# A change to a kernel

A Trainium2 kernel in Tile. Each change is traced through the code before it is run; then its result is given, and at the end why.

## The inputs

From the reference program:

~~~python
D_MODEL = 2048
BATCH = 1
SEQ = 256
DEPTH = 1
GRID_W = 64
MIX_W = D_MODEL
RWKV_W = MIX_W // 2
ATTN_W = MIX_W - RWKV_W
HEAD_DIM = 64
RWKV_HEADS = RWKV_W // HEAD_DIM
ATTN_Q_HEADS = ATTN_W // HEAD_DIM
ATTN_KV_HEADS = 4
KV_GROUPS = ATTN_Q_HEADS // ATTN_KV_HEADS
KV_W = ATTN_KV_HEADS * HEAD_DIM
DECAY_LORA = 96
AAA_LORA = 96
GATE_LORA = 256
GN_EPS = 64e-5
ROPE_THETA = 10000.0
ROPE_AXIS_DIM = HEAD_DIM // 2
Q_BLOCK = 128
NORM_EPS = 1e-6
PEER_HEADS = 8
PEER_KEY_DIM = 256
PEER_HALF = PEER_KEY_DIM // 2
N_KEYS = 128
N_EXPERTS = N_KEYS * N_KEYS
PEER_TOPK = 16
PEER_CHUNK = 128
RWKV_SPLITS = (RWKV_W, 2 * RWKV_W, 3 * RWKV_W,
               3 * RWKV_W + DECAY_LORA, 3 * RWKV_W + 2 * DECAY_LORA,
               3 * RWKV_W + 2 * DECAY_LORA + AAA_LORA, 3 * RWKV_W + 2 * DECAY_LORA + 2 * AAA_LORA)
RWKV_COLS = 3 * RWKV_W + 2 * DECAY_LORA + 2 * AAA_LORA + GATE_LORA
IN_SPLITS = (RWKV_COLS, RWKV_COLS + ATTN_W, RWKV_COLS + ATTN_W + KV_W)
def setup_inputs(seed: int = 0) -> dict:
    key = jax.random.key(seed)
    ks = jax.random.split(key, 32)
    L, D, C = DEPTH, D_MODEL, RWKV_W
    nrm = lambda k, shape, scale: jax.random.normal(k, shape, jnp.float32) * scale
    return {
        "x": nrm(ks[0], (BATCH, SEQ, D), 1.0),
        "w_in": nrm(ks[1], (L, D, IN_COLS), D ** -0.5),
        "mu_prev": jax.random.uniform(ks[2], (L, RWKV_COLS), jnp.float32, 0.0, 0.5),
        "mu_next": jax.random.uniform(ks[3], (L, RWKV_COLS), jnp.float32, 0.0, 0.5),
        "w0": jax.random.uniform(ks[4], (L, 2, C), jnp.float32, -6.0, -1.0),
        "w2": nrm(ks[5], (L, 2, DECAY_LORA, C), 0.5 * DECAY_LORA ** -0.5),
        "a0": nrm(ks[6], (L, 2, C), 0.1),
        "a2": nrm(ks[7], (L, 2, AAA_LORA, C), AAA_LORA ** -0.5),
        "g2": nrm(ks[8], (L, GATE_LORA, C), GATE_LORA ** -0.5),
        "k_k": 0.85 + nrm(ks[9], (L, C), 0.05),
        "k_a": 1.0 + nrm(ks[10], (L, C), 0.05),
        "r_k": nrm(ks[11], (L, RWKV_HEADS, HEAD_DIM), 0.1),
        "lnx_w": 1.0 + nrm(ks[12], (L, C), 0.02),
        "lnx_b": nrm(ks[13], (L, C), 0.01),
        "q_norm_w": 1.0 + nrm(ks[14], (L, HEAD_DIM), 0.02),
        "k_norm_w": 1.0 + nrm(ks[15], (L, HEAD_DIM), 0.02),
        "w_out": nrm(ks[16], (L, MIX_W, D), MIX_W ** -0.5),
        "norm1_w": 1.0 + nrm(ks[17], (L, D), 0.02),
        "norm2_w": 1.0 + nrm(ks[18], (L, D), 0.02),
        "w_pq": nrm(ks[19], (L, D, PEER_HEADS * PEER_KEY_DIM), D ** -0.5),
        "sub_keys": nrm(ks[20], (L, PEER_HEADS, 2, N_KEYS, PEER_HALF), PEER_HALF ** -0.5),
        "u_tab": nrm(ks[21], (L, N_EXPERTS, D), D ** -0.5),
        "v_tab": nrm(ks[22], (L, N_EXPERTS, D), 0.1),
        "normf_w": 1.0 + nrm(ks[23], (D,), 0.02),
    }
def setup_inputs(seed=0):
    import zlib
    import numpy as np
    out = dict(_drawn_inputs(seed))
    spreads = {}
    factors = {'w2': 5.91,
     'a0': 3.881,
     'k_k': 13.094,
     'k_a': 2.672,
     'lnx_w': 32.976,
     'lnx_b': 59.427,
     'q_norm_w': 8.0,
     'k_norm_w': 8.0,
     'norm1_w': 3.825,
     'norm2_w': 34.085,
     'normf_w': 8.29}
    for name, (base, spread) in spreads.items():
        noise = np.random.default_rng([zlib.crc32(name.encode()), seed]).standard_normal(out[name].shape)
        drawn = base * np.exp(spread * noise) if base else spread * noise
        out[name] = __import__('jax').numpy.asarray(drawn.astype(out[name].dtype))
    for name, factor in factors.items():
        out[name] = (out[name] * factor).astype(out[name].dtype)
    return out
~~~

## The kernel

This version passes the check below. Parts that the changes do not touch are left out, as marked.

~~~python
import numpy as np
import concourse.bass as bass
import concourse.tile as tile
from concourse import mybir
F = mybir.dt.float32
R = mybir.dt.float32r
BF = mybir.dt.bfloat16
U32 = mybir.dt.uint32
I32 = mybir.dt.int32
AF = mybir.ActivationFunctionType
OP = mybir.AluOpType
AX = mybir.AxisListType
PSUM = bass.MemoryType.PSUM
DRAM = bass.MemoryType.DRAM
PRM = {}
_o = 0
for _n, _w in (("mp", 30), ("mn", 30), ("w0", 16), ("a0", 16), ("kk", 8), ("ka", 8), ("rk", 8),
# ... lines 18 to 21 left out
CST = {}
_o = 0
for _n, _w in (("ident", 128), ("ones", 128), ("bones", 128), ("ml", 64), ("mr", 64),
               ("md", 32), ("h01", 2), ("carry", 256), ("iota", 128)):
    CST[_n] = (_o, _w)
    _o += _w
NCST = _o
RAWB = 4
# ... lines 30 to 35 stand in the diff
    def put(n, v):
        o, w = CST[n]
        c[:, o:o + w] = v.reshape(128, w)
    p = np.arange(128)
    h, l = p // 64, p % 64
    j = np.arange(64)
    put("ident", np.eye(128))
    put("ones", np.ones((128, 128)))
    put("bones", (h[:, None] == h[None]).astype(float))
    put("ml", (l[:, None] < j[None]).astype(float))
    put("mr", (l[:, None] <= j[None]).astype(float))
    put("md", -(l[:, None] % 32 < np.arange(32)[None]).astype(float))
    put("h01", np.stack([l < 32, l >= 32], 1).astype(float))
    put("carry", np.tile((np.arange(256) % 64 != 0).astype(float), (128, 1)))
    rot = np.zeros((128, 128))
    for q in range(128):
        b = q % 32
        if b < 16:
            rot[q + 16, q] = -1.0
        else:
            rot[q - 16, q] = 1.0
    swp = np.zeros((128, 128))
    swp[p, (p + 64) % 128] = 1.0
# ... lines 59 to 65 left out
    return c, np.concatenate([rot, swp, np.cos(ang), np.sin(ang)], 1).astype(np.float32)
def layout(i):
# ... lines 68 to 102 left out
    l2 = np.concatenate([f("w2")[0], f("a2")[0]], 0).reshape(4, 96, 4, 256)
# ... lines 104 to 112 left out
def body(tc, a, out, dbg={}):
    nc = tc.nc
    V, S, G, T = nc.vector, nc.scalar, nc.gpsimd, nc.tensor
    open_pools = []
    def pool(name, bufs=1, space=None, side=None):
        kw = {k: v for k, v in (("space", space), ("side", side)) if v is not None}
        if space is None or space == PSUM:
            kw["reuse_waits"] = "tile"
        c = tc.tile_pool(name=name, bufs=bufs, **kw)
        p = c.__enter__()
        open_pools.append((p, c))
        return p
# ... lines 125 to 131 left out
    def mm(o, l, r, start=True, stop=True):
        T.matmul(o, l, r, start=start, stop=stop, skip_group_check=True)
    def act(o, i, f=AF.Copy, **kw):
        S.activation(o, i, f, **kw)
    def tt(e, o, x, y, op):
        e.tensor_tensor(o, x, y, op=op)
# ... lines 138 to 141 left out
    C = lambda n: cst[:, CST[n][0]:CST[n][0] + CST[n][1]]
    Pm = lambda n, j=0, w=1: prm[:, PRM[n][0] + j:PRM[n][0] + j + w]
    ident, ones, bones = C("ident"), C("ones"), C("bones")
# ... lines 145 to 148 left out
    hw0 = der[:, 30:46]
    V.tensor_scalar(hw0, Pm("w0", 0, 16), 0.5, None, op0=OP.mult)
    ha0 = der[:, 46:62]
    V.tensor_scalar(ha0, Pm("a0", 0, 16), 0.5, None, op0=OP.mult)
    ka1 = der[:, 62:70]
    V.tensor_scalar(ka1, Pm("ka", 0, 8), -1.0, 1.0, op0=OP.mult, op1=OP.add)
# ... lines 155 to 157 left out
    rstdb = const.tile([128, 256], F)
# ... lines 159 to 167 left out
    def rsqrt(pool_, o, x, n, scale, add, guard=None):
        w = pool_.tile([128, 4, n], F, name=f"rs{n}")
        v, y, q, h = (w[:, j] for j in range(4))
        V.tensor_scalar(v, x, scale, add, op0=OP.mult, op1=OP.add)
        V.tensor_scalar(h.bitcast(I32), v.bitcast(I32), 1, None, op0=OP.logical_shift_right)
# ... lines 173 to 184 left out
    ps = pool("ps", 1, PSUM)
    NB = {"pr": 2, "pt": 1, "pc": 3}
    def bank(tag="pr"):
        return ps.tile([128, 512], F, name=tag, bufs=NB[tag])
    def pj(w=256):
        return pp.tile([128, w], F, name="pj")
    two = lambda p: p.rearrange("p (a b) -> p a b", a=2)
    stp = pool("st2")
    todo, raws, hl = [], {}, {}
    at_ = {"load": 0, "split": 0, "use": 0}
    def load_piece():
        i = at_["load"]
        raws[i] = stp.tile([128, 8, 128], F, name="raw", bufs=RAWB)
        todo[i][0](raws[i])
        at_["load"] += 1
    def split_piece():
        i = at_["split"]
        raw = raws.pop(i)
        H = stp.tile([128, 8, 128], R, name="wH", bufs=AHEAD + 1)
        L = stp.tile([128, 8, 128], R, name="wL", bufs=AHEAD + 1)
        act(H, raw)
        tt(todo[i][2], L, raw, H.bitcast(F), OP.subtract)
        hl[i] = (H, L)
        at_["split"] += 1
    def go():
        i = at_["use"]
        while at_["load"] < min(len(todo), i + AHEAD + RAWB):
            if at_["load"] >= at_["split"] + RAWB:
                split_piece()
            load_piece()
        while at_["split"] < min(len(todo), i + AHEAD + 1):
            split_piece()
        todo[i][1](*hl.pop(i))
        at_["use"] += 1
    def from_rows(src):
        return lambda raw: nc.sync.dma_start(raw, src)
    tasks = []
    def step():
        for t in list(tasks):
            if next(t, StopIteration) is StopIteration:
                tasks.remove(t)
    xp, done, zs, sgl_, tl_ = {}, set(), {}, [], []
# ... lines 227 to 240 stand in the diff
        V.scalar_tensor_tensor(zs[:, 1:], z[:, :-1], Pm("mp", n), zs[:, 1:], op0=OP.mult, op1=OP.add)
        V.scalar_tensor_tensor(zs[:, :-1], z[:, 1:], Pm("mn", n), zs[:, :-1], op0=OP.mult, op1=OP.add)
    def ev_lora(n, p):
        if n == 24:
            tl_.append(wk.tile([128, 4, 256], F, name="tl"))
        t = tl_[0][:, n - 24] if n < 28 else sgl[:, n - 28]
        yield from shift(n, p, t)
# ... lines 248 to 256 stand in the diff
            zs[nm, u] = wk.tile([128, 2, 256], F, name="z" + nm, bufs=2)
# ... lines 258 to 271 stand in the diff
                for b in range(2):
                    s = slice(b * 128, (b + 1) * 128)
# ... lines 274 to 280 stand in the diff
    def out_attn(n):
        def use(H, L):
            p = pj()
            for k in range(8):
                mm3(p, H[:, k], L[:, k], yS[0][:, 8 + k, 0], yS[0][:, 8 + k, 1], k == 0, k == 7)
            tasks.append(add_out([(n, p)]))
        return from_rows(a["wout"][n, :, 8:16, :]), use, V
# ... lines 288 to 296 left out
    def out_scan(m):
        def use(H, L):
            o = []
            for i in range(2):
                p = pj()
                for k in range(4):
                    mm3(p, H[:, 4 * i + k], L[:, 4 * i + k], yS[0][:, k, 0], yS[0][:, k, 1], k == 0, k == 3)
                o.append((2 * m + i, p))
            tasks.append(add_out(o))
        return two_rows(m, 0), use, V
    sqs = {}
    def square_sum(n):
        for b in range(2):
            mm(pss[:, b:b + 1], sqs[n][:, b * 128:(b + 1) * 128], ones[:, 0:1], n + b == 3, n == 15)
    def late(m):
        def use(H, L):
            for i in range(2):
                n = 2 * m + i
                p = bank()[:, :256] if n % 2 else pj()
# ... lines 316 to 337 left out
    def query(n, c):
        def use(H, L):
# ... lines 340 to 363 left out
        w = skp.tile([128, 128], F, name="mr", bufs=2)
# ... lines 365 to 367 left out
    def up(i, j, c, eng):
        def use(H, L):
            if c == 0:
                upp[i, j] = bank() if j else pj(512)
# ... lines 372 to 378 left out
        return from_rows(a["u"][2 * i + j, :, c:c + 8, :]), use, eng
    pd = {}
    def down(g, dc, e0, eng):
        last = g == 15 and dc == 3
        def part(b, e0, H, L):
            aH, aL = aHL[g]
            t = slice(b * 128, (b + 1) * 128)
            for e in range(2):
                mm3(pd[0][b], aH[:, e0 + e, t], aL[:, e0 + e, t], H[:, e], L[:, e], e0 + e == 0, e0 + e == 7)
        def use(H, L):
            H, L = (t.rearrange("p (e a) b -> p e (a b)", e=2) for t in (H, L))
            if e0 == 0:
                pd[0] = [bank("pc") for _ in range(2)]
            if last and e0 == 4:
                pd[1] = H, L
                return
            for b in range(2):
                if last and e0 == 6:
                    part(b, 4, *pd[1])
                part(b, e0, H, L)
                if e0 == 6:
                    o = acc[:, b, dc * 512:(dc + 1) * 512]
                    tt(V, o, pd[0][b], o, OP.add)
# ... lines 402 to 414 stand in the diff
    todo += [out_scan(m) for m in range(8)]
    NO = len(todo)
    todo += [late(m) for m in range(8)]
    todo += [query(n, c) for n in range(16) for c in (0, 8)]
    ups = [(i, j, c) for i in range(64) for j in range(2) for c in (0, 8)]
    eng_of = lambda: V if len(todo) % 3 == 0 else G
    for r, (i, j, c) in enumerate(ups[:4 * NSB]):
        todo.append(up(i, j, c, V if 9 <= r < ROUTE + 68 else G))
    for g in range(16):
        for dc in range(4):
            for e0 in range(0, 8, 2):
                todo.append(down(g, dc, e0, eng_of()))
        for x in ups[4 * NSB + 16 * g:4 * NSB + 16 * g + 16]:
            todo.append(up(*x, eng_of()))
# ... lines 429 to 434 left out
    pro = pool("pro", side="right")
    xrs = [pro.tile([128, 4, 256], F, name=f"xr{c}") for c in range(4)]
    def tokens(c):
        for k in range(4):
            n = 4 * c + k
            act(xS[:, n, 0], xrs[c][:, k], AF.Copy, scale=Pm("n1", n))
            V.scalar_tensor_tensor(xS[:, n, 1], xrs[c][:, k], Pm("n1", n), xS[:, n, 0].bitcast(F),
                                   op0=OP.mult, op1=OP.subtract)
    def squares(c):
        sq = pro.tile([128, 4, 256], F, name="xq", bufs=2)
        act(sq, xrs[c], AF.Square)
# ... lines 446 to 460 stand in the diff
    rstd = const.tile([128, 2, 1], F)
# ... lines 462 to 470 stand in the diff
            mm(pss[:, b:b + 1], sms[c][:, b * 128:(b + 1) * 128], ones[:, 0:1], c + b == 0, c == 3)
    rsqrt(const, rstd[:, :, 0], pss, 2, 1.0 / 2048, 1e-6)
    go()
    psb = bank("pt")[:, :256]
    for b in range(2):
        T.transpose(psb[:, b * 128:(b + 1) * 128], rstd.to_broadcast([128, 2, 128])[:, b], ident)
    act(rstdb, psb)
    step()
# ... lines 479 to 486 stand in the diff
        p = bank(bt)[:, :8].rearrange("p (b i h) -> p b i h", b=2, i=2)
        for b in range(2):
            for i in range(2):
                mm(p[:, b, i], sq[:, i, b * 128:(b + 1) * 128], bones[:, 0:128:64], b + i == 0, True)
        rsqrt(pl, s1, p.rearrange("p b i h -> p (b i h)"), 8, scale, add, guard)
    def headspread(s2, s1, bt="pr"):
        p = two(bank(bt))
        for i in range(2):
            for b in range(2):
                T.transpose(p[:, i, b * 128:(b + 1) * 128],
                            s2[:, 4 * b + 2 * i:4 * b + 2 * i + 2].rearrange("p h n -> p (h n)"), ident)
        return p
    def widen(pl, s1, name, bufs=1):
        s2 = pl.tile([128, 8, 64], F, name=name, bufs=bufs)
        act(s2, s1[:, :, None].to_broadcast([128, 8, 64]))
        return s2
    D2 = [dr.tile([4, 128, 4, 8, 64], F, name=f"D{u}") for u in range(4)]
    DV = [dr.tile([4, 128, 4, 64], F, name=f"V{u}") for u in range(4)]
    own = [slice(0, 64), slice(64, 128)]
    oth = own[::-1]
    Ptp = [wk.tile([128, 4, 65], F, name=f"Pt{i}") for i in range(2)]
    for i in range(2):
        V.memset(Ptp[i][:, :, 0:1], 1.0)
    def rev(t, d):
        return t[:, ::-1] if d else t
    c4 = lambda t: t.rearrange("p (c n) -> p c n", n=64)
    bc4 = lambda n, s: C(n)[s, None, :].to_broadcast([C(n)[s].shape[0], 4, C(n).shape[1]])
    ALL = slice(0, 128)
    tri, pcs, kks, ksums, los = {}, {}, {}, {}, {}
    def heads_of(u):
        if u % 2 == 0:
            k = u // 2
            tri[k] = (ldp.tile([128, 32, 32], F, name="L21", bufs=2), ldp.tile([128, 32, 32], F, name="Ld"))
# ... lines 520 to 526 stand in the diff
        yield
# ... lines 528 to 537 stand in the diff
            while not ((9 + 2 * u,) in done and (u < 2 or ("P", u - 2) in done)):
# ... lines 539 to 633 stand in the diff
                V.scalar_tensor_tensor(ksum[:, i], ksum[:, i], rkh[:, 2 * u + i:2 * u + i + 1], zr[:, i],
                                       op0=OP.mult, op1=OP.mult)
            yield
            p = bank()
            mm(p, bones, ksum)
            tt(V, yb[:, 2 * u:2 * u + 2], two(p), zv, OP.mult)
            done.add(("P", u))
    f32 = lambda t: t.rearrange("p a b -> p (a b)")
    inv = {}
    def inverse(k):
        Ld = tri[k][1]
        tt(V, Ld, Ld, C("md")[:, :, None].to_broadcast([128, 32, 32]), OP.mult)
        yield
        Ts = hole(0, [128, 32, 32])
        V.transpose(f32(Ts), f32(Ld))
        yield
        tm = hole(2, [128, 1024])
        for r in range(1, 31):
            o = tm[:, :(31 - r) * r].rearrange("p (t c) -> p t c", c=r)
            tt(V, o, Ts[:, r + 1:, r:r + 1].to_broadcast([128, 31 - r, r]),
               Ts[:, r:r + 1, :r].to_broadcast([128, 31 - r, r]), OP.mult)
# ... lines 655 to 663 left out
    def merge(k):
        L21 = tri[k][0]
        T1, T2 = inv[k]
        for j, u in enumerate((2 * k, 2 * k + 1)):
            TT = hole(2, [128, 16, 64])
            g = slice(16 * j, 16 * j + 16)
            for x in range(2):
                act(TT[:, :, 32 * x:32 * x + 32], T2[:, :, g].rearrange("p t g -> p g t"), AF.Copy,
                    scale=C("h01")[:, x:x + 1])
            p = bank().rearrange("p (g n) -> p g n", n=32)
            for i in range(16):
                for h in range(2):
                    mm(p[64 * h + 32:64 * h + 64, i], L21[64 * h:64 * h + 32, 16 * j + i],
                       T1[64 * h:64 * h + 32, :, 16 * j + i])
            G1 = hole(4, [128, 16, 32])
            for h in range(2):
                s = slice(64 * h + 32, 64 * h + 64)
                act(G1[s], p[s])
            yield
            p = bank().rearrange("p (g n) -> p g n", n=32)
            for i in range(16):
                for h in range(2):
                    s = slice(64 * h + 32, 64 * h + 64)
                    mm(p[64 * h:64 * h + 32, i], G1[s, i], T2[s, :, 16 * j + i])
            for h in range(2):
                s = slice(64 * h, 64 * h + 32)
                act(TT[s, :, 32:64], p[s])
            for ch in range(4):
                nc.sync.dma_start(D2[u][:, :, ch, 7].rearrange("c p n -> p c n"), TT[:, 4 * ch:4 * ch + 4])
            yield
# ... lines 694 to 745 stand in the diff
                yield
            yield from qk_block(g, Pm("qn"))
            done.add(("qk", g))
    pes, pts, sms_, pys = {}, {}, {}, {}
    def scores(e):
        at2 = pools["at2"]
# ... lines 752 to 763 stand in the diff
        pes[e] = at2.tile([128, 2, 256], F, name="pe", bufs=2)
        for b in range(2):
            act(pes[e][:, b], p[:, b], AF.Exp, scale=0.125, bias=mx[:, b:b + 1],
                accum_out=sms_[g][:, b, hq:hq + 1])
    def turned(e):
        p = two(bank())
        pe = pes.pop(e)
        for sb in range(2):
            for b in range(2):
                T.transpose(p[:, sb, b * 128:(b + 1) * 128], pe[:, b, sb * 128:(sb + 1) * 128], ident)
        pts[e] = pools["at2"].tile([128, 2, 256], F, name="pt", bufs=2)
        act(pts[e], p)
    def values(e):
        g, hq = divmod(e, 4)
        if hq == 0:
            pys[g] = bank("pt").rearrange("p (b a n) -> p b a n", a=4, n=64)
# ... lines 780 to 794 stand in the diff
            if e > 1:
                values(e - 2)
            if 0 < e < 17:
                turned(e - 1)
            if e < 16:
                while ("qk", g) not in done:
                    yield
                scores(e)
            yield
    def attended():
        for g in range(4):
            while not (g in yA and yS):
                yield
            y = yA[g].rearrange("p b a n -> p b (a n)")
            p = two(bank())
            for j in range(2):
                for b in range(2):
                    T.transpose(p[:, j, b * 128:(b + 1) * 128], y[:, b, j * 128:(j + 1) * 128], ident)
            s = slice(8 + 2 * g, 10 + 2 * g)
            act(yS[0][:, s, 0], p)
            tt(V, yS[0][:, s, 1], p, yS[0][:, s, 0].bitcast(F), OP.subtract)
            yield
        done.add("A")
    QD = nc.scalar
    heads8 = [(j, ch, h) for j in range(2) for ch in range(4) for h in range(2)]
    p8 = lambda: bank("pc").rearrange("p (j c n) -> p j c n", j=2, c=4)
    def chunk_load(us, c):
        PK = [pools["ck"].tile([128, 4, 8, 64], F, name="PK", bufs=4) for _ in us]
        VV = pools["ck"].tile([128, 2, 4, 2, 64], F, name="VV", bufs=2)
        for j, u in enumerate(us):
            QD.dma_start(PK[j], D2[u][c])
            for h in range(2):
                QD.dma_start(VV[oth[h], j, :, h], DV[u][(c + h) % 4, oth[h]])
        return PK, VV
    def chain(k):
        us, Pc = (2 * k, 2 * k + 1), pcs[k]
        rwc = pools["rwc"]
        heads = heads8
        y = ldp.tile([128, 32, 32], F, name="L21", bufs=2)
        y = y.rearrange("p (j i a) b -> p j i (a b)", j=2, i=2).rearrange("p j i (c n) -> p j i c n", n=64)
        N = None
        nxt = chunk_load(us, 0)
        yield
        for c in range(4):
# ... lines 839 to 848 stand in the diff
                mm(pX[own[h], j, ch], PK[j][r, ch, h], VV[r, j, ch, h])
            X = rwc.tile([128, 2, 4, 64], F, name="X")
            act(X, pX)
            yield
            pY = p8()
            if c:
                for j, ch, h in heads:
                    mm(pY[own[h], j, ch], N[own[h], j, ch], PK[j][own[h], ch, 6], j + ch == 0, False)
            pU = p8()
            for j, ch, h in heads:
                mm(pU[own[h], j, ch], PK[j][own[h], ch, 7], X[own[h], j, ch])
            act(VV[own[0], :, :, 0], pU[own[0]], AF.Copy, scale=-1.0)
            V.tensor_scalar(VV[own[1], :, :, 1], pU[own[1]], -1.0, None, op0=OP.mult)
            yield
            if c < 3:
                pN = p8()
                for j, ch, h in heads:
                    mm(pN[own[h], j, ch], PK[j][:, ch, 4 + h], VV[:, j, ch, h])
                N2 = rwc.tile([128, 2, 4, 64], F, name="N", bufs=2)
                pcb = Pc[:, :, :, c:c + 1].to_broadcast([128, 2, 4, 64])
                if c:
# ... lines 870 to 875 stand in the diff
            if c < 2:
                act(yf, pY[:, :, 0:2])
                act(yw, pY[:, :, 2:4])
            else:
                tt(V, yf, pY[:, :, 0:2], yf, OP.add)
                tt(V, yw, pY[:, :, 2:4], yw, OP.add)
# ... lines 882 to 888 stand in the diff
        done.add(("C", k))
    def epilogue(u, y):
        rwc = pools["rwc"]
        j_ = u % 2
        g2 = rwc.tile([128, 2, 256], F, name=f"g2{j_}")
        nc.sync.dma_start(g2, a["g2"][u])
        p = bank("pc")
        mm(p, bones, y)
        V.scalar_tensor_tensor(y, two(p), -1.0 / 64, y, op0=OP.mult, op1=OP.add)
        q = rwc.tile([128, 2, 256], F, name="N", bufs=2)
        act(q, y, AF.Square)
        yield
        s1 = rwc.tile([128, 8], F, name=f"s1{j_}")
        headsum(rwc, q, s1, 1.0 / 64, 64e-5, bt="pc")
        s2 = widen(rwc, s1, "N", 2)
        yield
        tt(V, y, y, headspread(s2, s1, bt="pc"), OP.mult)
# ... lines 906 to 911 stand in the diff
                mm(p[:, i * 256:(i + 1) * 256], g2[:, k, i * 128:(i + 1) * 128], sgl[:, k], k == 0, k == 1)
        gt = rwc.tile([128, 2, 256], F, name=f"g2{j_}")
        act(gt, two(p))
        yield
        tt(V, y, y, yb[:, 2 * u:2 * u + 2], OP.add)
        tt(V, y, y, gt, OP.mult)
        s = slice(2 * u, 2 * u + 2)
        act(yS[0][:, s, 0], y)
        tt(V, yS[0][:, s, 1], y, yS[0][:, s, 0].bitcast(F), OP.subtract)
    def chains():
        for k in range(2):
            while not (("M", k) in done and "ck" in pools):
                yield
            yield from chain(k)
    x2T = []
    x2 = lambda n: x2T[n // 4][:, n % 4]
    yS = []
    def reorder():
# ... lines 930 to 936 stand in the diff
            yield
# ... lines 938 to 944 stand in the diff
        if i == NX and not yS:
            yS.append(actp.tile([128, 16, 2, 256], R, name="xy"))
        if NX <= i < NA:
            ok = "A" in done and bool(x2T)
# ... lines 949 to 956 stand in the diff
    close(pools["ck"], pools["rwc"], pools["at2"], at, ldp, yB)
    close(yp)
    accp = pool("accp", side="right")
    hhp = pool("hhp", side="right")
    hh = hhp.tile([128, 16, 2, 256], R, name="hh")
    tk = pool("tk", side="right")
    skp = pool("skp", side="right")
    s2p = pool("s2p", side="right")
    pss = bank("pc")
# ... lines 966 to 968 left out
    for m in range(8):
        go()
# ... lines 971 to 974 left out
    rb2 = const.tile([128, 256], F, name="rstdb")
# ... lines 976 to 978 left out
    def sums(h, b):
        v, w = val[:, b, 2 * h], val[:, b, 2 * h + 1]
        cd = cds[h, b] = tk.tile([128, 80], F, name="cd", bufs=3)
        act(cd[:, 0:16], w, AF.Identity, bias=v[:, 0:1])
        for i in range(1, 8):
            act(cd[:, 8 + 8 * i:16 + 8 * i], w[:, 0:8], AF.Identity, bias=v[:, i:i + 1])
        act(cd[:, 72:80], v[:, 8:16], AF.Identity, bias=w[:, 0:1])
    def second():
        for h, b in list(cds):
            w = tk.tile([128, 80], F, name="mr2", bufs=2)
# ... lines 989 to 1018 left out
    SX.append(actp.tile([128, 16, 2, 256], F, name="xy"))
    def turn(b, c):
# ... lines 1021 to 1030 left out
        V.tensor_reduce(gs, gt, axis=AX.X, op=OP.add)
# ... lines 1032 to 1036 left out
        V.tensor_scalar(row, bx, 3, None, op0=OP.logical_shift_right)
        V.tensor_scalar(col, bx, 7, None, op0=OP.bitwise_and)
        mx, i0, g8 = (tk.tile([128, 128], F, name=n) for n in ("mx", "i0", "g8"))
        act(mx, bx, AF.Relu, bias=shift[:, 0:1])
        act(i0, row, AF.Relu, bias=shift[:, 1:2])
        act(g8, row, AF.Abs, bias=shift[:, 1:2])
        act(g8, g8, AF.Relu, bias=shift[:, 2:3], scale=-8.0)
# ... lines 1044 to 1104 left out
    for _ in parts:
# ... lines 1106 to 1160 left out
        act(fo, fo, AF.Copy, scale=rf)
# ... lines 1162 to 1217 left out
    for g in range(16):
        nxt = ready(g + 1) if g < 15 else iter(())
# ... lines 1220 to 1227 left out
        for _ in nxt:
# ... lines 1229 to 1231 left out
        if g == 10:
            for c in range(4):
                nfb.append(sp[0].tile([128, 512], F, name="S"))
# ... lines 1235 to 1250 left out
~~~

## The check

Each version is built for the chip and then run in the instruction-level simulator with its race detector on. The run must end, and the outputs must be finite and agree with the reference within bounds. A version can fail by a data race, a semaphore race, a deadlock, NaN or inf, wrong values, a read of memory that it has not written, or a refusal by the build. The simulator fills memory that was never written with NaN and refuses most reads of bytes that still belong to an earlier tile. Tile gives a tile its slot at its first write; tiles of one tag take their slots in the order in which the code first writes them, while other ready work may be reordered; a deadlock over slots is found when the kernel is built.

## Change 1, to the kernel above

~~~diff
--- before.py
+++ after.py
@@ -30,6 +30,7 @@
 NSB = 26
 AHEAD = 3
 ROUTE = 21
+IRATE = (3, 4)
 EXPC = float(np.exp(-0.5))
 def constants():
     c = np.zeros((128, NCST), np.float32)
@@ -227,14 +228,14 @@
     def x_block(n, c, evict):
         def use(H, L):
             if c == 0:
-                xp[n] = pj()
+                xp[n] = bank()[:, :256] if n == 24 else pj()
             for k in range(8):
                 mm3(xp[n], H[:, k], L[:, k], xS[:, c + k, 0], xS[:, c + k, 1], c + k == 0, c + k == 15)
             if c:
                 tasks.append(evict(n, xp.pop(n)))
         return from_rows(a["win"][n, :, c:c + 8, :]), use, V
     def shift(n, p, zs):
-        z = wk.tile([128, 256], F, name="z", bufs=2)
+        z = pools.get("at2", wk).tile([128, 256], F, name="z", bufs=2)
         tt(V, z, p, rstdb, OP.mult)
         act(zs, z, AF.Identity, scale=c0[:, n:n + 1])
         yield
@@ -248,9 +249,12 @@
         yield
         if n < 26:
             act(t, t, AF.Tanh)
+        if n == 27:
+            done.add("tl")
         elif n > 27:
             act(t, t, AF.Tanh, scale=0.5)
             G.tensor_scalar(t, t, 0.5, 0.5, op0=OP.mult, op1=OP.add)
+            done.add(n)
     def ev_unit(n, p):
         nm, u, i = "rkv"[n // 8], n % 8 // 2, n % 2
         if i == 0:
@@ -258,14 +262,18 @@
         yield from shift(n, p, zs[nm, u][:, i])
         done.add((n,))
     def ev_attn(n, p):
-        tt(V, zA[:, (n - 30) // 2, n % 2], p, rstdb, OP.mult)
+        g = (n - 30) // 2
+        if g not in zA:
+            zA[g] = (at if g in (0, 4) else pools["at2"]).tile([128, 2, 256], F, name=f"zA{g}")
+        tt(V, zA[g][:, n % 2], p, rstdb, OP.mult)
         done.add((n,))
         yield
-    pv2 = []
+    pv2, vA, zA, pools = [], [], {}, {}
     def v_piece(c):
         def use(H, L):
             if c == 0:
                 pv2.extend(pj() for _ in range(2))
+                vA.append(at.tile([128, 2, 256], F, name="vA"))
             H, L = (t.rearrange("p (a b) n -> p a (b n)", b=2) for t in (H, L))
             for k in range(4):
                 kk_ = 4 * c + k
@@ -274,7 +282,7 @@
                     mm3(pv2[b], xS[:, kk_, 0, s], xS[:, kk_, 1, s], H[:, k], L[:, k], kk_ == 0, kk_ == 15)
             if c == 3:
                 for b in range(2):
-                    act(vA[:, b], pv2[b], AF.Identity, scale=rstd[:, b])
+                    act(vA[0][:, b], pv2[b], AF.Identity, scale=rstd[:, b])
                 done.add("V")
         return (lambda raw: nc.sync.dma_start(raw.rearrange("p (a b) n -> p a (b n)", b=2),
                                               a["wv"][:, 4 * c:4 * c + 4, :])), use, V
@@ -402,13 +410,15 @@
                     if g == 15:
                         finish(b, dc, o)
         return from_rows(a["v"][g, dc, :, e0:e0 + 2].rearrange("p e (a b) -> p (e a) b", a=4)), use, eng
-    blocks = [(n, ev_lora) for n in range(24, 30)]
+    blocks = [(8, ev_unit), (9, ev_unit)] + [(n, ev_lora) for n in range(24, 28)]
     for u in range(4):
-        blocks += [(b + 2 * u + i, ev_unit) for b in (8, 0, 16) for i in range(2)]
+        blocks += [(b + 2 * u + i, ev_unit) for b in (8, 0, 16)[u == 0:] for i in range(2)]
     blocks += [(n, ev_attn) for n in (38, 39, 30, 31)]
     todo += [x_block(n, c, ev) for n, ev in blocks for c in (0, 8)]
     todo += [v_piece(c) for c in range(4)]
+    NQ = len(todo)
     todo += [x_block(n, c, ev_attn) for n in range(32, 38) for c in (0, 8)]
+    todo += [x_block(n, c, ev_lora) for n in (28, 29) for c in (0, 8)]
     NX = len(todo)
     todo += [out_attn(n) for n in range(16)]
     NA = len(todo)
@@ -446,15 +456,16 @@
         sm = pro.tile([128, 256], F, name="xs", bufs=4)
         V.tensor_reduce(sm, sq.rearrange("p k t -> p t k"), axis=AX.X, op=OP.add)
         return sm
-    for c in range(4):
+    nc.sync.dma_start(xrs[0], a["xT"][:, 0:4, :])
+    load_piece()
+    for c in range(1, 4):
         nc.sync.dma_start(xrs[c], a["xT"][:, 4 * c:4 * c + 4, :])
-        if c == 1:
+        if c > 1:
             load_piece()
-    load_piece()
     nc.sync.dma_start(cst, a["cst"])
     tokens(0)
+    split_piece()
     tokens(1)
-    split_piece()
     tokens(2)
     split_piece()
     tokens(3)
@@ -462,9 +473,11 @@
     dr = pool("dr", 1, DRAM)
     wk = pool("wk", 1)
     go()
+    go()
     sms = [squares(0), squares(1)]
     go()
     sms += [squares(2), squares(3)]
+    go()
     pss = bank("pt")[:, 0:2]
     for c in range(4):
         for b in range(2):
@@ -479,8 +492,6 @@
     close(pro)
     ldp = pool("ldp", 1, side="right")
     at = pool("at", side="right")
-    zA = at.tile([128, 5, 2, 256], F, name="zA")
-    vA = at.tile([128, 2, 256], F, name="vA")
     go()
     step()
     def headsum(pl, sq, s1, scale, add, guard=None, bt="pr"):
@@ -520,7 +531,7 @@
             pcs[k] = ldp.tile([128, 2, 4, 4], F, name="Pc", bufs=2)
         zk = zs["k", u]
         kk = kks[u] = wk.tile([128, 2, 256], F, name="kk", bufs=2)
-        kq = wk.tile([128, 2, 256], F, name="kq")
+        kq = ksums[u] = wk.tile([128, 2, 256], F, name="ks", bufs=2)
         for i in range(2):
             act(kk[:, i], zk[:, i], AF.Copy, scale=Pm("kk", 2 * u + i))
         act(kq, kk, AF.Square)
@@ -528,10 +539,10 @@
         s1 = wk.tile([128, 8], F, name="s1")
         headsum(wk, kq, s1, 1.0, 0.0, 1e12)
         yield
-        s2 = widen(wk, s1, "kq")
+        s2 = kq.rearrange("p i t -> p (i t)").rearrange("p (g n) -> p g n", n=64)
+        act(s2, s1[:, :, None].to_broadcast([128, 8, 64]))
         yield
         tt(V, kk, kk, headspread(s2, s1), OP.mult)
-        ksums[u] = wk.tile([128, 2, 256], F, name="ks", bufs=2)
         done.add(("head", u))
     def all_heads():
         for u in range(4):
@@ -539,95 +550,116 @@
                 yield
             yield from heads_of(u)
             yield
-    def operands(u, i):
-        zk, zr, zv = (zs[n, u] for n in "krv")
-        kk, ksum, Pc = kks[u], ksums[u], pcs[u // 2][:, u % 2]
+    def operands(u, i, d):
+        zk, kk, ksum, Pc = zs["k", u], kks[u], ksums[u], pcs[u // 2][:, u % 2]
         L21, Ld = tri[u // 2]
         tl = tl_[0]
         tile_ = lambda shape, n: wk.tile(shape, F, name=f"{n}{i}")
-        for d in range(2):
-            ch = 2 * d + i
-            j = 2 * u + i
-            lo = los[u, d]
-            p = bank()
-            mm(p[:, :256], lo[:, 0, i * 128:(i + 1) * 128], tl[:96, d])
-            mm(p[:, 256:], lo[:, 1, i * 128:(i + 1) * 128], tl[:96, 2 + d])
-            sg, av, a2 = (tile_([128, 256], n) for n in ("sg", "av", "a2"))
-            act(sg, p[:, :256], AF.Tanh, scale=0.5, bias=hw0[:, d * 8 + j:d * 8 + j + 1])
-            act(av, p[:, 256:], AF.Tanh, scale=0.5, bias=ha0[:, d * 8 + j:d * 8 + j + 1])
-            G.tensor_scalar(sg, sg, 0.5, 0.5, op0=OP.mult, op1=OP.add)
-            G.tensor_scalar(av, av, 0.5, 0.5, op0=OP.mult, op1=OP.add)
-            G.tensor_scalar(a2, av, Pm("ka", j), ka1[:, j:j + 1], op0=OP.mult, op1=OP.add)
-            vp = tile_([128, 5, 64], "vp")
-            G.tensor_copy(vp[:, 1:5], c4(rev(zv[:, i], d)))
-            G.tensor_copy(vp[:, 0], c4(rev(zv[:, i], d))[:, 3])
-            yield
-            cs = tile_([128, 256], "cs")
-            V.tensor_tensor_scan(cs, C("carry"), rev(sg, d), 0.0, op0=OP.mult, op1=OP.add)
-            Pt = Ptp[i]
-            iP = tile_([128, 256], "iP")
-            act(Pt[:, :, 1:], c4(cs), AF.Exp, scale=-EXPC)
-            act(iP, cs, AF.Exp, scale=EXPC)
-            act(Pc[:, ch], Pt[:, :, 64])
-            tt(V, av, kk[:, i], av, OP.mult)
-            kd = ksum[:, i] if d == 0 else a2
-            tt(V, kd, zk[:, i], a2, OP.mult)
-            yield
-            AK = tile_([128, 4, 2, 64], "AK")
-            pk = tile_([128, 4, 7, 64], "pk")
+        ch = 2 * d + i
+        j = 2 * u + i
+        lo = los[u, d]
+        p = bank()
+        mm(p[:, :256], lo[:, 0, i * 128:(i + 1) * 128], tl[:96, d])
+        mm(p[:, 256:], lo[:, 1, i * 128:(i + 1) * 128], tl[:96, 2 + d])
+        sg, av, a2 = (tile_([128, 256], n) for n in ("sg", "av", "a2"))
+        act(sg, p[:, :256], AF.Tanh, scale=0.5, bias=hw0[:, d * 8 + j:d * 8 + j + 1])
+        act(av, p[:, 256:], AF.Tanh, scale=0.5, bias=ha0[:, d * 8 + j:d * 8 + j + 1])
+        G.tensor_scalar(sg, sg, 0.5, 0.5, op0=OP.mult, op1=OP.add)
+        G.tensor_scalar(av, av, 0.5, 0.5, op0=OP.mult, op1=OP.add)
+        G.tensor_scalar(a2, av, Pm("ka", j), ka1[:, j:j + 1], op0=OP.mult, op1=OP.add)
+        yield
+        yield
+        cs = tile_([128, 256], "cs")
+        V.tensor_tensor_scan(cs, C("carry"), rev(sg, d), 0.0, op0=OP.mult, op1=OP.add)
+        Pt = Ptp[i]
+        iP = tile_([128, 256], "iP")
+        act(Pt[:, :, 1:], c4(cs), AF.Exp, scale=-EXPC)
+        act(iP, cs, AF.Exp, scale=EXPC)
+        act(Pc[:, ch], Pt[:, :, 64])
+        tt(V, av, kk[:, i], av, OP.mult)
+        kd = ksum[:, i] if d == 0 else a2
+        tt(V, kd, zk[:, i], a2, OP.mult)
+        yield
+        yield
+        while not {(1 + 2 * u,), (17 + 2 * u,)} <= done:
+            yield
+        zr, zv = zs["r", u], zs["v", u]
+        AK = tile_([128, 4, 3, 64], "AK")
+        pk = tile_([128, 4, 7, 64], "pk")
+        tt(V, AK[:, :, 0], c4(rev(av, d)), c4(iP), OP.mult)
+        tt(V, AK[:, :, 1], c4(rev(kd, d)), c4(iP), OP.mult)
+        act(AK[own[1], :, 2], AK[own[1], :, 0])
+        tt(V, pk[:, :, 0], c4(rev(kk[:, i], d)), Pt[:, :, 0:64], OP.mult)
+        tt(V, pk[:, :, 6], c4(rev(zr[:, i], d)), Pt[:, :, 1:], OP.mult)
+        if d:
+            tt(V, ksum[:, i], ksum[:, i], kd, OP.add)
+        vp = tile_([128, 5, 64], "vp")
+        G.tensor_copy(vp[:, 1:5], c4(rev(zv[:, i], d)))
+        G.tensor_copy(vp[:, 0], c4(rev(zv[:, i], d))[:, 3])
+        half.add((u, i, d))
+        yield
+        yield
+        while turn:
+            yield
+        turn.add(1)
+        vf = vp.rearrange("p c n -> p (c n)")
+        p = bank()
+        for w in range(4):
+            T.transpose(p[:, w * 128:(w + 1) * 128], vf[:, w * 64:w * 64 + 128], ident)
+        Ah = [[AK[s, c, h:h + 2].rearrange("p a n -> p (a n)") for h, s in enumerate(own)] for c in range(4)]
+        ph = [bank("pc").rearrange("p (c n) -> p c n", c=4) for _ in own]
+        for c in range(4):
             for h, s in enumerate(own):
-                tt(V, AK[s, :, h], c4(rev(av, d))[s], c4(iP)[s], OP.mult)
-                tt(V, AK[s, :, 1 - h], c4(rev(kd, d))[s], c4(iP)[s], OP.mult)
-                tt(V, pk[s, :, h], c4(rev(kk[:, i], d))[s], Pt[s, :, 0:64], OP.mult)
-            tt(V, pk[:, :, 6], c4(rev(zr[:, i], d)), Pt[:, :, 1:], OP.mult)
-            if d:
-                tt(V, ksum[:, i], ksum[:, i], kd, OP.add)
-            yield
-            vf = vp.rearrange("p c n -> p (c n)")
-            p = bank()
-            for w in range(4):
-                T.transpose(p[:, w * 128:(w + 1) * 128], vf[:, w * 64:w * 64 + 128], ident)
-            ph = [bank("pc").rearrange("p (c n) -> p c n", c=4) for _ in own]
-            for c in range(4):
-                for h, s in enumerate(own):
-                    mm(ph[h][:, c], AK[s, c].rearrange("p a n -> p (a n)"), pk[s, c, h:7:6 - h])
-            pa = bank("pt")
-            for c in range(4):
-                T.transpose(pa[:, c * 128:(c + 1) * 128], AK[:, c].rearrange("p a n -> p (a n)"), ident)
-            p = p.rearrange("p (w h n) -> p w h n", w=4, h=2)
-            Vm = tile_([128, 4, 64], "Vm")
-            for h in range(2):
-                act(Vm[oth[h]], p[oth[h], :, h])
-            nc.sync.dma_start(DV[u][:, :, ch].rearrange("w p n -> p w n"), Vm)
-            yield
-            g = 16 * (u % 2) + 4 * ch
+                mm(ph[h][:, c], Ah[c][h], pk[s, c, 0:7:6])
+        pa = [bank(t)[:, :256].rearrange("p (c n) -> p c n", c=4) for t in ("pc", "pt")]
+        for c in range(4):
             for h, s in enumerate(own):
-                p = ph[h]
-                tt(V, pk[oth[h], :, h], p[oth[h], :, 0:64], bc4("ml", oth[h]), OP.mult)
-                tt(V, pk[:, :, 2 + h], p[:, :, 64:128], bc4("mr", ALL), OP.mult)
-                act(L21[64 * h:64 * h + 32, g:g + 4], p[64 * h:64 * h + 32, :, 32:64], AF.Copy, scale=-1.0)
-                for b in range(2):
-                    q = slice(64 * h + 32 * b, 64 * h + 32 * b + 32)
-                    act(Ld[q, :, g:g + 4], p[q, :, 32 * b:32 * b + 32].rearrange("p g t -> p t g"))
-            act(pk[:, :, 4:6], pa.rearrange("p (c h n) -> p c h n", c=4, h=2))
-            nc.sync.dma_start(D2[u][:, :, ch, 0:7].rearrange("c p x n -> p c x n"), pk)
-            yield
+                T.transpose(pa[h][:, c], Ah[c][h], ident[s, s])
+        p = p.rearrange("p (w h n) -> p w h n", w=4, h=2)
+        Vm = tile_([128, 4, 64], "Vm")
+        for h in range(2):
+            act(Vm[oth[h]], p[oth[h], :, h])
+        nc.sync.dma_start(DV[u][:, :, ch].rearrange("w p n -> p w n"), Vm)
+        yield
+        yield
+        g = 16 * (u % 2) + 4 * ch
+        for h, s in enumerate(own):
+            p = ph[h]
+            tt(V, pk[oth[h], :, 1], p[oth[h], :, 0:64], bc4("ml", oth[h]), OP.mult)
+            tt(V, pk[:, :, 2 + h], p[:, :, 64:128], bc4("mr", ALL), OP.mult)
+            act(L21[64 * h:64 * h + 32, g:g + 4], p[64 * h:64 * h + 32, :, 32:64], AF.Copy, scale=-1.0)
+            for b in range(2):
+                q = slice(64 * h + 32 * b, 64 * h + 32 * b + 32)
+                act(Ld[q, :, g:g + 4], p[q, :, 32 * b:32 * b + 32].rearrange("p g t -> p t g"))
+        for h in range(2):
+            act(pk[:, :, 4 + h], pa[h])
+        turn.clear()
+        D = D2[u][:, :, ch].rearrange("c p x n -> p c x n")
+        nc.sync.dma_start(D[own[0], :, 0:7], pk[own[0]])
+        for x, y in ((slice(0, 1), slice(1, 2)), (slice(1, 2), slice(0, 1)), (slice(2, 7), slice(2, 7))):
+            nc.sync.dma_start(D[own[1], :, x], pk[own[1], :, y])
+        fin[u] = fin.get(u, 0) + 1
+    half, turn = set(), set()
     fin = {}
-    def lane(i):
+    def operand_tasks():
+        last = {}
         for u in range(4):
-            while not (("head", u) in done and (17 + 2 * u,) in done and (1 + 2 * u,) in done):
+            while not (("head", u) in done and "tl" in done):
                 yield
-            if i == 0:
-                for d in range(2):
-                    los[u, d] = wk.tile([96, 2, 256], F, name=f"lo{d}")
-                    nc.sync.dma_start(los[u, d], a["l2"][u][:, d::2])
-            for _ in range(1 + 2 * i):
-                yield
-            yield from operands(u, i)
-            fin[u] = fin.get(u, 0) + 1
+            for d in range(2):
+                los[u, d] = wk.tile([96, 2, 256], F, name=f"lo{d}")
+                nc.sync.dma_start(los[u, d], a["l2"][u][:, d::2])
+            for d in range(2):
+                for i in range(2):
+                    while i in last and last[i] not in half:
+                        yield
+                    last[i] = (u, i, d)
+                    tasks.append(operands(u, i, d))
+                    for _ in range(3):
+                        yield
     def bonuses():
         for u in range(4):
-            while fin.get(u, 0) < 2:
+            while fin.get(u, 0) < 4:
                 yield
             ksum, zr, zv = ksums[u], zs["r", u], zs["v", u]
             for i in range(2):
@@ -694,52 +726,47 @@
         done.add(("M", k))
     def inverses():
         for k in range(2):
-            while ("P", 2 * k + 1) not in done:
+            while fin.get(2 * k + 1, 0) < 4:
                 yield
-            rate = (3, 4)[k]
+            rate = IRATE[k]
             for n, _ in enumerate(inverse(k)):
                 if n % rate == rate - 1:
                     yield
             yield
             yield from merge(k)
-    def late_pools():
-        pools["at2"] = pool("at2", side="right")
-        rope = pools["at2"].tile([128, 768], F, name="rope")
-        nc.sync.dma_start(rope, a["rope"])
-        for n, (s, e) in {"rot": (0, 128), "swp": (128, 256), "cos": (256, 512), "sin": (512, 768)}.items():
-            RP[n] = rope[:, s:e]
-        kW.append(pools["at2"].tile([128, 2, 256], F, name="kW"))
-    pools, RP, kW = {}, {}, []
+    rope = at.tile([128, 768], F, name="rope")
+    nc.sync.dma_start(rope, a["rope"])
+    RP = {"rot": rope[:, 0:128], "swp": rope[:, 128:256], "cos": rope[:, 256:512], "sin": rope[:, 512:768]}
+    kW = at.tile([128, 2, 256], F, name="kW")
     c2 = lambda n: RP[n][:, None, :].to_broadcast([128, 2, 256])
     def qk_block(n, w):
-        at2 = pools["at2"]
-        z = zA[:, n]
-        q = at2.tile([128, 2, 256], F, name="aq")
+        z = zA[n]
+        q = at.tile([128, 2, 256], F, name="aq")
         act(q, z, AF.Square)
         act(z, z, AF.Copy, scale=w)
         yield
-        s1 = at2.tile([128, 8], F, name="s1")
-        headsum(at2, q, s1, 1.0 / 64, 1e-6)
-        yield
-        s2 = widen(at2, s1, "aq")
+        s1 = at.tile([128, 8], F, name="s1")
+        headsum(at, q, s1, 1.0 / 64, 1e-6)
+        yield
+        s2 = widen(at, s1, "aq")
         yield
         tt(V, z, z, headspread(s2, s1), OP.mult)
         yield
         p = bank()
         mm(p, RP["rot"], z)
-        q = at2.tile([128, 2, 256], F, name="aq")
+        q = at.tile([128, 2, 256], F, name="aq")
         tt(V, q, two(p), c2("sin"), OP.mult)
         tt(V, z, z, c2("cos"), OP.mult)
         yield
         tt(V, z, z, q, OP.add)
         yield
     def all_qk():
-        while not ({(38,), (39,)} <= done and "at2" in pools):
+        while not {(38,), (39,)} <= done:
             yield
         yield from qk_block(4, Pm("kn"))
         p = bank()
-        mm(p, RP["swp"], zA[:, 4])
-        act(kW[0], two(p))
+        mm(p, RP["swp"], zA[4])
+        act(kW, two(p))
         yield
         for g in range(4):
             while not {(30 + 2 * g,), (31 + 2 * g,)} <= done:
@@ -752,12 +779,12 @@
         g, hq = divmod(e, 4)
         i, h = divmod(hq, 2)
         s = slice(64 * h, 64 * h + 64)
-        kt = zA[s, 4, g // 2] if g % 2 == h else kW[0][s, g // 2]
+        kt = (zA[4] if g % 2 == h else kW)[s, g // 2]
         if hq == 0:
             sms_[g] = at2.tile([128, 2, 4], F, name="sm", bufs=2)
         p = two(bank())
         for b in range(2):
-            mm(p[:, b], zA[s, g, i, b * 128:(b + 1) * 128], kt)
+            mm(p[:, b], zA[g][s, i, b * 128:(b + 1) * 128], kt)
         mx = at2.tile([128, 2], F, name="mx", bufs=2)
         V.tensor_reduce(mx, p, axis=AX.X, op=OP.max)
         V.tensor_scalar(mx, mx, -0.125, None, op0=OP.mult)
@@ -780,15 +807,15 @@
         py, pt = pys[g], pts.pop(e)
         for b in range(2):
             for sb in range(2):
-                mm(py[:, b, hq], pt[:, sb, b * 128:(b + 1) * 128], vA[:, sb, g * 64:(g + 1) * 64],
+                mm(py[:, b, hq], pt[:, sb, b * 128:(b + 1) * 128], vA[0][:, sb, g * 64:(g + 1) * 64],
                    sb == 0, sb == 1)
         if hq == 3:
-            yA[g] = pools["at2"].tile([128, 2, 4, 64], F, name="yA")
+            yA[g] = zA[g].rearrange("p b (a n) -> p b a n", n=64)
             V.reciprocal(sms_[g], sms_[g])
             tt(V, yA[g], py, sms_[g][:, :, :, None].to_broadcast([128, 2, 4, 64]), OP.mult)
     yA = {}
     def attend():
-        while not (NX <= at_["use"] + 2 and ("P", 3) in done and "V" in done and ("qk", 0) in done):
+        while not ("at2" in pools and "V" in done and ("qk", 0) in done):
             yield
         for e in range(18):
             g, hq = divmod(e, 4)
@@ -839,10 +866,6 @@
             PK, VV = nxt
             if c < 3:
                 nxt = chunk_load(us, c + 1)
-            if c:
-                act(VV[own[0], :, :, 0], N[own[0]])
-                V.tensor_copy(VV[own[1], :, :, 1], N[own[1]])
-                yield
             pX = p8()
             for j, ch, h in heads:
                 r = ALL if c else oth[h]
@@ -870,6 +893,8 @@
                     tt(V, N2, pN, N, OP.add)
                 tt(V, N2, N2 if c else pN, pcb, OP.mult)
                 N = N2
+                for h in range(2):
+                    V.tensor_copy(nxt[1][own[h], :, :, h], N[own[h]])
             for j, ch, h in heads:
                 mm(pY[own[h], j, ch], VV[:, j, ch, h], PK[j][:, ch, 2 + h], not c, True)
             yf, yw = y[:, :, :, c], y[:, :, :, 3 - c, ::-1]
@@ -882,7 +907,7 @@
             yield
         es = [epilogue(u, y[:, j].rearrange("p a c n -> p a (c n)")) for j, u in enumerate(us)]
         for _ in es[0]:
-            next(es[1])
+            next(es[1], None)
             yield
         for _ in es[1]:
             pass
@@ -906,6 +931,8 @@
         for i in range(2):
             j = 2 * u + i
             act(y[:, i], y[:, i], AF.Identity, scale=Pm("lw", j), bias=Pm("lb", j))
+        while not (yS and {28, 29} <= done):
+            yield
         p = bank("pc")
         for i in range(2):
             for k in range(2):
@@ -930,7 +957,7 @@
         while ("P", 3) not in done:
             yield
         close(wk)
-        late_pools()
+        pools["at2"] = pool("at2", side="right")
         pools["rwc"] = pool("rwc", 1)
         pools["ck"] = pool("ck")
         while ("M", 1) not in done:
@@ -938,7 +965,8 @@
         for k in range(4):
             x2T.append(hole(k, [128, 4, 256]))
             nc.sync.dma_start(x2T[k], a["xT"][:, 4 * k:4 * k + 4])
-    tasks += [all_heads(), lane(0), lane(1), bonuses(), inverses(), reorder(), all_qk(), attend(), attended(), chains()]
+    tasks += [all_heads(), operand_tasks(), bonuses(), inverses(), reorder(), all_qk(), attend(), attended(), chains()]
+    slots = 0
     while at_["use"] < NO or ("C", 1) not in done:
         i = at_["use"]
         ok = i < NO
@@ -949,8 +977,13 @@
         elif NA <= i < NO:
             ok = ("C", 0) in done
         for u in range(2, 4):
-            if 12 + 12 * u < i < NX and ("P", u - 2) not in done:
+            if 8 + 12 * u < i < NX and ("P", u - 2) not in done:
                 ok = False
+        if NQ < i < NX and "at2" not in pools:
+            ok = False
+        slots += 1
+        if "at2" in pools and i < NX and slots % 2:
+            ok = False
         if ok:
             go()
         step()
~~~

### Trace

1. The hunks in order.
 - `IRATE`: constants only.
 - `x_block`: n==24 takes tag "pr" instead of `pj`. `shift`: z comes from at2 once that exists.
 - `ev_lora`: adds done marks "tl", 28, 29.
 - `ev_attn`/`v_piece`: zA becomes one tile per group and vA is made on first use.
 - Task list: blocks 8, 9 first, 28, 29 last, new index NQ.
 - Prologue: three loads, four `go()`.
 - `heads_of`: kq becomes the "ks" tile.
 - `operands`: one task per (u,i,d), AK of 3 slots, pk slots 0/1 swapped for the upper half, pa in two banks, lock `turn`.
 - `inverses` waits on fin. Rope and kW move to at; yA aliases zA.
 - `chain`: N is copied into the next VV early. `epilogue` waits for 28/29. New gates in the main loop.

2. Does n==24 in "pr" collide with, or starve, other users? The four prologue calls are 8c0, 8c8, 9c0, 9c8, which take two `pj` tiles. The fifth `go()` is 24c0, in "pr". The next `step()` runs only the evictions of 8 and 9, which use no bank, because `all_heads` joins `tasks` later. Then comes 24c8 and its eviction. No other "pr" tile is asked for in between, and 25 reuses a `pj` that the evictions have already read. Closed.

3. Loads and splits in the prologue: three `load_piece`, with RAWB=4, then two `split_piece`. `go` tops up under its own test `at_["load"] >= at_["split"] + RAWB`. `todo` order has 8, 9, 24..27 at indices 0-11, u=0's r,v at 12-19, u=1 at 20-31, u=2 at 32-43, u=3 at 44-55. The gate `8 + 12 * u < i` stops at 33 and 45. Index 33 is the c=8 half whose eviction makes the third "zk", so the bufs=2 tiles wait for P(u-2). P0 needs only indices up to 19 and "tl" (index 11), so no loop arises.

4. AK, middle trip h=1: slots 0 and 1 are written on all partitions; slot 2 only on `own[1]`. Is slot 2 read where it was never written? `Ah[c][0] = AK[own0, c, 0:2]`, `Ah[c][1] = AK[own1, c, 1:3]`. The lower half never reads slot 2. Contents are (av,kd) for h=0 and (kd,av) for h=1, the same order as the old slots h and 1-h.

5. pk: kk now sits in slot 0 for both halves; `pk[oth[h], :, 1]` receives the masked product. In the lower half, slot 0 is kk and slot 1 comes from ph[1], as before. In the upper half the old layout was slot 0 product, slot 1 kk, so it is swapped. The stores `(slice(0, 1), slice(1, 2)), (slice(1, 2), slice(0, 1))` swap them back on the way to D2. Slots 2-6 go straight and `merge` writes 7. The moving operand `pk[s, c, 0:7:6]` is slots 0 and 6, [64,2,64], matching 128 output columns.

6. Transposes: input [64,128], `ident[s, s]` [64,64] on the same partitions, output [128,64]; four of them fill 256 columns. The two halves start on different row tiles. The Trainium skill's PSUM page says that two TensorE writes from different row tiles into one bank collide; here pa[0] is in "pc" and pa[1] in "pt", and ph[0], ph[1] are separate banks. "pc" has 3 buffers: ph, ph, pa. `turn` is held from before these allocations until after their reads, so two lanes never ask for six. "pt" is otherwise used by the prologue and `values`, which needs at2, hence P3.

7. Can the next (u,i,d) write AK or pk before the previous one emits its reads? Suppose half at step h. The next is appended at h+1, starts h+2, writes AK at h+6. The previous tries the lock at h+2; the other lane can delay it by at most two steps, so it reads AK by h+4 and pk by h+6, earlier in the task list. sg, av, a2, cs, iP and Pt are last read before `half.add`. `lo{d}` is reissued only after the last task started; that task was appended three yields earlier. Closed.

8. Does `Ld` (bufs=1) get overwritten by u=2 before `inverse(0)` reads it? Let (1,1,1) start at s: fin by s+10 at latest. (2,0,0) starts no earlier than s+3 and reaches its Ld write at s+11. `inverses` stands earlier in the list and with rate 3 emits the mask and the transpose in its first step, s+11 at latest, ahead. fin[3]=4 also implies u=2's tasks finished, per lane order.

9. "ks": kq is squared, summed by headsum, overwritten by s2, transposed, and only then "head" is set and `kd` overwrites it. Each is the same tile with tracked dependences. d=1 adds onto ksum after d=0 passed half; bonuses wait for fin 4.

10. `close(wk)` follows P3: does any suspended task still hold wk bytes? P3 needs four fins for u=3, which need r and v of u=3. Blocks 30, 31, 38, 39 use no z. Indices above NQ wait for "at2", so 28, 29 allocate z in at2, and zA1..3 are made only at NQ+1 and later. `tl_[0]` is not touched for n>=28. The old later reset of `pools` is removed, so the early dict survives.

11. Attention: `yA[g]` overwrites zA[g] at e=4g+5, after all four `scores` of group g were emitted; nobody else reads zA[g]. vA is created at c==0 and filled at c==3 before "V". The kt selection keeps [s, g//2].

12. Chain: at c=0..2, `nxt[1][own[h], :, :, h]` takes N[own[h]], [64,2,4,64], the same bytes that the removed copies wrote. At c=0 the first X reads only `oth[h]`, loaded by DMA; own is then filled from pU. At c>=1 r=ALL finds both halves written. VV has 2 buffers and nxt is already allocated.

13. Epilogue waits for yS and 28, 29. yS is made when i==NX, and the blocks up to NX need only at2; `slots % 2` only alternates. When es[0] ends, es[1]'s condition already holds, so its final `for` cannot spin. The later `def turn(b, c)` rebinds `turn` only after these tasks have ended.

14. Space: wk loses kq (2 KiB) and gains 1 KiB per lane in AK, net zero. at goes from 12 KiB to about 13.2 KiB, while at2 shrinks by about 1 KiB. The total cannot be formed; growth is small.

15. The riskiest new access is the three-slot AK and swapped pk layout; `AK[s, c, h:h + 2]` and the swapped stores close it. The lock and the step counts close buffer reuse. No fault follows from the printed lines; the forecast is a pass, with the remaining doubt in space and slot order.

Verdict before the run: it passes the check (chance of passing: 82 in 100).

### Result

The version passed the check.

## Why change 1 passed

A near version deadlocked:

~~~text
DeadlockException: Deadlock detected!
Tile yA_5442 (needed by I-5444, InstTensorTensor from kernel.py::138) is waiting for a slot of tag 'yA' (without tag= or offset=, a tile's tag is its name) of pool 'at2' (bufs=1); all of that tag's slots are held by yA_5107.
Tile pt_5465 (needed by I-5466, InstMatmult from kernel.py::134) is waiting for a slot of tag 'pt' (without tag= or offset=, a tile's tag is its name) of pool 'ps' (bufs=1); all of that tag's slots are held by pt_5144.
[cut]
~~~

From that version to this one:

~~~diff
--- before.py
+++ after.py
@@ -255,4 +255,5 @@
             act(t, t, AF.Tanh, scale=0.5)
             G.tensor_scalar(t, t, 0.5, 0.5, op0=OP.mult, op1=OP.add)
+            done.add(n)
     def ev_unit(n, p):
         nm, u, i = "rkv"[n // 8], n % 8 // 2, n % 2
@@ -611,8 +612,8 @@
             for h, s in enumerate(own):
                 mm(ph[h][:, c], Ah[c][h], pk[s, c, 0:7:6])
-        pa = bank("pt").rearrange("p (c h n) -> p c h n", c=4, h=2)
+        pa = [bank(t)[:, :256].rearrange("p (c n) -> p c n", c=4) for t in ("pc", "pt")]
         for c in range(4):
             for h, s in enumerate(own):
-                T.transpose(pa[:, c, h], Ah[c][h], ident[s, s])
+                T.transpose(pa[h][:, c], Ah[c][h], ident[s, s])
         p = p.rearrange("p (w h n) -> p w h n", w=4, h=2)
         Vm = tile_([128, 4, 64], "Vm")
@@ -631,5 +632,6 @@
                 q = slice(64 * h + 32 * b, 64 * h + 32 * b + 32)
                 act(Ld[q, :, g:g + 4], p[q, :, 32 * b:32 * b + 32].rearrange("p g t -> p t g"))
-        act(pk[:, :, 4:6], pa)
+        for h in range(2):
+            act(pk[:, :, 4 + h], pa[h])
         turn.clear()
         D = D2[u][:, :, ch].rearrange("c p x n -> p c x n")
@@ -809,5 +811,5 @@
                    sb == 0, sb == 1)
         if hq == 3:
-            yA[g] = pools["at2"].tile([128, 2, 4, 64], F, name="yA")
+            yA[g] = zA[g].rearrange("p b (a n) -> p b a n", n=64)
             V.reciprocal(sms_[g], sms_[g])
             tt(V, yA[g], py, sms_[g][:, :, :, None].to_broadcast([128, 2, 4, 64]), OP.mult)
@@ -930,4 +932,6 @@
             j = 2 * u + i
             act(y[:, i], y[:, i], AF.Identity, scale=Pm("lw", j), bias=Pm("lb", j))
+        while not (yS and {28, 29} <= done):
+            yield
         p = bank("pc")
         for i in range(2):
@@ -937,6 +941,4 @@
         act(gt, two(p))
         yield
-        while not yS:
-            yield
         tt(V, y, y, yb[:, 2 * u:2 * u + 2], OP.add)
         tt(V, y, y, gt, OP.mult)
~~~

The easiest place to break was the attention output's storage. `attended` cannot read `yA[g]` until `while not (g in yA and yS)` passes, and `yS` is made only at `if i == NX and not yS`. Yet `attend` may now start once "at2", "V" and ("qk", 0) exist, before NX.

The near version put each `yA[g]` in a "yA" slot of 'at2' with bufs=1. The message says yA_5442 (I-5444, InstTensorTensor) waited for yA_5107. Likely these are groups 1 and 0: the traced code writes the second before the first's reader. Then pt_5465 (I-5466, InstMatmult), likely group 2's `pys`, waited on pt_5144, which I-5444 reads. The deciding rule is the message's slot rule plus the stated first-write order, with each engine here held to its written order by `tc.manual_schedule`, so that the first tile's reader cannot go ahead. Nothing reached a chip.

Here `yA[g] = zA[g].rearrange(...)` takes no slot. `zA[g]` is separate per group (names zA0 to zA3), and its last reader, `scores(4g+3)`, is emitted before `values(4g+3)` runs at e = 4g+5.

Other near-version lines were not run: one "pt" bank for transposes from two row tiles, which the Trainium skill's PSUM page says collide, and an epilogue reading `sgl` without waiting for 28 and 29. This version uses two banks and `while not (yS and {28, 29} <= done)`.

The trace in hindsight. No step's conclusion is false, but step 11's "nobody else reads zA[g]" is too wide: `qk_block(g, Pm("qn"))` reads it too, before ("qk", g), which `attend` awaits ahead of `scores`. Step 11 decided it: the write at e=4g+5 follows all four `scores` of group g, which are the last to read the old contents of `zA[g]`. It did not say that the alias also removes a one-slot wait on `yS`, which is what the near version died of, and step 15 named AK and pk as the riskiest access instead. Steps 6 and 13 cover the other two differences, the banks and the epilogue's wait. Step 2 leaned on the unprinted buffer count of `pp`, and step 8 on the unprinted tail of `inverse`. The pass settles, for the build and simulator, the space doubt of step 14 and the slot-order doubt of step 15.

To carry over. When a change lets a producer start earlier, check that each output tile whose reader waits on a later event has its own storage, because the second write can then be traced before the first tile's reader, and with one slot per tag this deadlocks if that reader is held behind work that waits for the second write.
